# A change to a kernel

A Trainium2 kernel in Tile for eight cores. Each change is traced through the code before it is run; then its result is given, and at the end why.

## The inputs

From the reference program:

~~~python
D_MODEL = 1024
BATCH = 1
SEQ = 1024
DEPTH = 2
N_HEADS = 16
N_KV_HEADS = 4
HEAD_DIM = 64
GROUP = N_HEADS // N_KV_HEADS
ATTN_WIDTH = N_HEADS * HEAD_DIM
KV_WIDTH = N_KV_HEADS * HEAD_DIM
WINDOW = 128
BLOCK = 128
ATTN_IN = 2 * ATTN_WIDTH + 2 * KV_WIDTH
POOL_WIDTH = D_MODEL
POOL_WINDOWS = (2, 4, 8, 16)
N_POOL_GROUPS = len(POOL_WINDOWS)
POOL_GC = POOL_WIDTH // N_POOL_GROUPS
POOL_IN = 2 * POOL_WIDTH
N_MIXERS = 2
N_A = (DEPTH + 1) // 2
N_B = DEPTH // 2
EPS = 1e-6
DEPTH_2 = 1
GRID_W = 64
N_META = 16
NA_HEADS = 8
NA_HEAD_DIM = 64
NA_WIDTH = NA_HEADS * NA_HEAD_DIM
NA_WIN_H = 8
NA_WIN_W = 16
HG_HEADS = 4
HG_DK = 128
HG_DV = 128
HG_KDIM = HG_HEADS * HG_DK
HG_VDIM = HG_HEADS * HG_DV
HG_CHUNK = 16
D_FF = 4 * D_MODEL
IN_SPLIT = (NA_WIDTH, NA_WIDTH, NA_WIDTH,
            HG_KDIM, HG_KDIM, HG_KDIM, HG_VDIM, HG_VDIM,
            D_MODEL, D_MODEL)
IN_COLS = sum(IN_SPLIT)
_drawn_inputs = setup_float32
def setup_float32(seed=0):
    out = dict(first_inputs(seed))
    for name, value in second_inputs(seed + 1).items():
        if name != "x":
            out[name + "_2"] = value
    return out
def setup_float32(seed=0):
    import zlib
    import numpy as np
    out = dict(_drawn_inputs(seed))
    spreads = {}
    factors = {'attn_sinks': 8.0, 'hg_norm_2': 3.246, 'na_rpb_2': 8.0, 'hg_lb_logits_2': 3.477}
    for name, (base, spread) in spreads.items():
        noise = np.random.default_rng([zlib.crc32(name.encode()), seed]).standard_normal(out[name].shape)
        drawn = base * np.exp(spread * noise) if base else spread * noise
        out[name] = __import__('jax').numpy.asarray(drawn.astype(out[name].dtype))
    for name, factor in factors.items():
        out[name] = (out[name] * factor).astype(out[name].dtype)
    return out
def setup_inputs():
    return {k: jnp.asarray(v).astype(jnp.bfloat16) for k, v in setup_float32(0).items()}
~~~

## The kernel

This version passes the check below. Parts that the changes do not touch are left out, as marked.

~~~python
import ml_dtypes
import numpy as np
import concourse.bass as bass
import concourse.tile as tile
from concourse import mybir
from concourse.kernels.custom_comms.mesh import (
    tile_mesh_allgather_device,
    tile_mesh_alltoall_device,
)
BF = mybir.dt.bfloat16
F32 = mybir.dt.float32
U16 = mybir.dt.uint16
ACT = mybir.ActivationFunctionType
ALU = mybir.AluOpType
AX = mybir.AxisListType
G = [list(range(8))]
EPS = 1e-6
NEG = -1e30
NRING = 10
T2 = 17
T4 = 9
LEVELS = (1, 2, 4, 8, 16, 32, 64)
def input_shard_spec():
    return {}
def _consts():
# ... lines 26 to 52 left out
    for hh in range(2):
# ... lines 54 to 68 left out
    for h in (16, 8, 4, 2, 1):
        same = (i // (2 * h)) == (j // (2 * h))
        lv.append(same & (i % (2 * h) < h) & (j % (2 * h) >= h))
        lv.append(same & (i % (2 * h) >= h) & (j % (2 * h) < h))
    lv.append(np.broadcast_to(i == j, (128, 32)))
    c["lvl"] = np.ascontiguousarray(np.stack(lv, 1).astype(np.uint16))
    return c
def kernel(tc, ins, outs):
    nc = tc.nc
    v, s, pe, gp, sy = nc.vector, nc.scalar, nc.tensor, nc.gpsimd, nc.sync
    C = {k: nc.inline_tensor(a, name="cst_" + k) for k, a in _consts().items()}
    pid = nc.partition_id()
    lo, hi = slice(0, 64), slice(64, 128)
    import contextlib
    with contextlib.ExitStack() as ctx:
        P = lambda name, bufs: ctx.enter_context(tc.sbuf_pool(name=name, bufs=bufs))
        cp = P("const", 1)
        wp = P("weights", NRING)
        ap = P("act", 1)
        sp = P("small", 3)
        psum = ctx.enter_context(tc.psum_pool(name="psum", bufs=6))
        psumt = ctx.enter_context(tc.psum_pool(name="psumt", bufs=2))
        dpool = ctx.enter_context(tc.tile_pool(name="dram", bufs=1, space=bass.MemoryType.DRAM))
        ctx.enter_context(nc.allow_non_contiguous_dma(reason="per-core columns and small tables"))
        ctx.enter_context(tc.manual_schedule())
        def mm_bank():
            return psum.tile([128, 512], F32, name="mm", tag="mm")
        def tr_bank():
            return psumt.tile([128, 1024], BF, name="tr", tag="tr")
        def t2(name, shape=(128, 8, 128), dt=BF):
            return ap.tile(list(shape), dt, name=name, tag="t2", bufs=T2)
        def t4(name, shape=(128, 1024), dt=F32):
            return ap.tile(list(shape), dt, name=name, tag="t4", bufs=T4)
        def wtile():
            return wp.tile([128, 8, 512], BF, name="w", tag="w")
        def kpn(src, p=128):
            return src.rearrange("(k p) n -> p k n", p=p)
        def wload(src, c0, n=512):
            t = wtile()
            sy.dma_start(out=t[:, :, :n], in_=kpn(src[:, c0 : c0 + n]))
            return t
        X = ins["x"][0]
# ... lines 111 to 113 left out
        ident = cp.tile([128, 128], BF, name="ident")
        s.dma_start(out=ident[:], in_=C["ident"][:])
        zt = ap.tile([23, 64], BF, name="zt")
        gp.memset(zt[:], 0.0)
        s.dma_start(out=zt[4:19, 17:48], in_=ins["na_rpb_2"][0, bass.ds(pid, 1)].rearrange("o a b -> (o a) b"))
        rows = cp.tile([44, 128], BF, name="rows")
        s.dma_start(out=rows[0:16], in_=ins["norm_g"][:].rearrange("i (k p) -> (i k) p", p=128))
        swa = cp.tile([128, 512], BF, name="swa")
        s.dma_start(
            out=swa[:].rearrange("p (a n) -> p a n", a=2),
            in_=C["swa"][bass.ds(pid, 1)].rearrange("o p n -> p o n").to_broadcast([128, 2, 256]),
        )
        mhalf = cp.tile([128, 4], F32, name="mhalf")
        gp.memset(mhalf[:], -0.5)
        CT = dpool.tile([3, 16, 23, 32], BF, name="CT")
        def row_load(i, vec):
            n = 4 if i == 5 else 8
            sy.dma_start(out=rows[8 * i : 8 * i + n], in_=vec.rearrange("(k p) -> k p", p=128))
        W1 = ins["attn_w_in"][0]
        W2 = ins["pool_w_in"][0]
        WI = ins["w_in_2"][0]
        w_kv = wload(W1, 1024)
        sink = cp.tile([128, 16], BF, name="sink")
# ... lines 137 to 144 left out
        bands = cp.tile([128, 4, 128], BF, name="bands")
        sy.dma_start(out=bands[:], in_=C["bands"][bass.ds(pid, 1)].rearrange("o p g n -> (o p) g n"))
        halo = cp.tile([128, 4, 16], BF, name="halo")
# ... lines 148 to 151 left out
        lbl = ap.tile([128, 2], BF, name="lbl")
# ... lines 153 to 160 left out
        fg = cp.tile([128, 1024], BF, name="fg")
        sy.dma_start(out=fg[:], in_=ins["final_g"][:].partition_broadcast(128))
        w_o2 = [wload(ins["pool_w_out"][0], 0), wload(ins["pool_w_out"][0], 512)]
        nab = cp.tile([128, 6, 384], BF, name="nab")
        def bias_rows(hh):
            for rl in range(8):
                d0 = 4 + rl - 4 * hh
                gp.dma_start(
                    out=nab[rl * 16 : rl * 16 + 16, hh * 3 : hh * 3 + 3, :].rearrange("p c (a b) -> p c a b", a=12),
                    in_=CT[:, :, d0 : d0 + 12, :].rearrange("c p a b -> p c a b"),
                )
        gT = cp.tile([128, 44], F32, name="gT")
        gcol = {}
        def put_gcol(r0, r1, names):
            tb = tr_bank()
            pe.transpose(tb[:, 0:r1], rows[0:r1], ident[0:r1, 0:r1])
            v.tensor_copy(gT[:, r0:r1], tb[:, r0:r1])
            for i, name in enumerate(names):
                gcol[name] = gT[:, r0 + 8 * i : r0 + 8 * i + (4 if name == "hg" else 8)]
        def sq(parts, n=128, eng="s"):
            ss = sp.tile([128, 2], F32, name="ss", tag="ss", bufs=4)
            for i, a in enumerate(parts):
                junk = sp.tile([128, 1024], BF, name="junk", tag="junk", bufs=1)
                w = a.shape[-1]
                if eng == "s":
                    s.activation(junk[:n, 0:w], a, ACT.Square, scale=1.0 / 32, accum_out=ss[:n, i : i + 1])
                else:
                    v.scalar_tensor_tensor(junk[:n, 0:w], a, 1.0 / 1024, a, ALU.mult, ALU.mult, accum_out=ss[:n, i : i + 1])
            return ss
        def rstd(ss, n=128, parts=2):
            if parts == 1:
                v.tensor_scalar(ss[:n, 0:1], ss[:n, 0:1], EPS, None, ALU.add)
            else:
                v.tensor_scalar(ss[:n, 0:1], ss[:n, 0:1], ss[:n, 1:2], EPS, ALU.add, ALU.add)
            if parts == 3:
                v.tensor_tensor(ss[:n, 0:1], ss[:n, 0:1], ss[:n, 2:3], ALU.add)
            r = sp.tile([128, 1], F32, name="r", tag="r", bufs=4)
            gp.tensor_tensor(r[:n], ss[:n, 0:1], mhalf[:n, 0:1], ALU.pow)
            return r
        halves = [slice(0, 512), slice(512, 1024)]
        def to_T(src, r, gname, out3, n=128, split=True):
            h = scaled(src, r, n, split)
            transposed(h, gname, out3, n)
        def scaled(src, r, n=128, split=True):
            h = sp.tile([128, 1024], BF, name="h", tag="h", bufs=2)
            v.tensor_scalar(h[:n, halves[0]], src[:, halves[0]], r[:n], None, ALU.mult)
            if split:
                s.activation(h[:n, halves[1]], src[:, halves[1]], ACT.Copy, scale=r[:n])
            else:
                v.tensor_scalar(h[:n, halves[1]], src[:, halves[1]], r[:n], None, ALU.mult)
            return h
        def transposed(h, gname, out3, n=128):
            tbs = [tr_bank(), tr_bank()]
            for k in range(8):
                pe.transpose(tbs[k // 4][:, (k % 4) * n : (k % 4) * n + n], h[:n, k * 128 : (k + 1) * 128], ident[:n, :n])
            for i in range(2 if n < 128 else 1):
                v.tensor_tensor(
                    out3[:, 4 * i : 4 * i + 4], tbs[i][:, 0 : 4 * n].rearrange("p (k n) -> p k n", k=4),
                    gcol[gname][:, 4 * i : 4 * i + 4, None].to_broadcast([128, 4, n]), ALU.mult,
                )
            if n == 128:
                for k in range(4):
                    s.activation(out3[:, 4 + k], tbs[1][:, k * n : k * n + n], ACT.Copy, scale=gcol[gname][:, 4 + k : 5 + k])
        def silu2(dst, src, n=512):
            th = sp.tile([128, 512], F32, name="th", tag="th", bufs=2)
            s.activation(th[:, :n], src, ACT.Tanh, scale=0.5)
            v.scalar_tensor_tensor(dst, th[:, :n], 1.0, src, ALU.add, ALU.mult)
# ... lines 228 to 242 left out
        kTs = [ap.tile([128, 2, 256], BF, name=f"kT{i}", tag="t2", bufs=T2) for i in range(2)]
# ... lines 244 to 258 left out
        flat = lambda t: t.rearrange("p j n -> p (j n)")
        def proj_T(w, hx):
            b = mm_bank()
            for j in range(4):
                for k in range(8):
                    pe.matmul(b[:, j * 128 : j * 128 + 128], w[:, k, j * 128 : j * 128 + 128], hx[:, k, :], start=k == 0, stop=k == 7)
            return b
        hO = hT[:, :, 128:256]
        def q_evac(c, b):
            s.activation(flat(qT[:, 4 * c : 4 * c + 4, :]), b[:], ACT.Copy, scale=0.125)
        nsink = cp.tile([128, 16], F32, name="nsink")
        v.tensor_scalar(nsink[:], sink[:], -1.0, None, ALU.mult)
        st = {}
        def att_m(u):
            c, two = divmod(u, 2)
            ll = slice(64 * two, 64 * two + 64)
            nm = sp.tile([128, 4], F32, name="nm", tag="nm")
# ... lines 276 to 289 left out
            es = sp.tile([128, 4], F32, name="es", tag="es")
            v.tensor_tensor(es[:], nm[:], hs, ALU.subtract)
            st[u] = banks, nm, es
        def att_e(u):
            banks, nm, es = st[u]
            pr = sp.tile([128, 4, 256], BF, name="pr", tag="pr", bufs=2)
            den = sp.tile([128, 4], F32, name="den", tag="den")
            for i in range(4):
                s.activation(pr[:, i], banks[i // 2][:, (i % 2) * 256 : (i % 2) * 256 + 256], ACT.Exp, bias=nm[:, i : i + 1], accum_out=den[:, i : i + 1])
            s.activation(es[:], es[:], ACT.Exp)
            st[u] = pr, den, es
        def att_n(u):
            pr, den, es = st[u]
            v.tensor_tensor(den[:], den[:], es[:], ALU.add)
            rd = sp.tile([128, 4], F32, name="rd", tag="rd")
            v.reciprocal(rd[:], den[:])
            for j in range(4):
                v.tensor_scalar(pr[:, j], pr[:, j], rd[:, j : j + 1], None, ALU.mult)
        def att_t(u):
            pr = st[u][0]
            tb = tr_bank()
            for j in range(4):
                for b in range(2):
                    pe.transpose(tb[:, (2 * j + b) * 128 : (2 * j + b) * 128 + 128], pr[:, j, b * 128 : b * 128 + 128], ident[:])
            pts = sp.tile([128, 1024], BF, name="pts", tag="pts", bufs=2)
            v.tensor_copy(pts[:], tb[:])
            st[u] = pts
# ... lines 317 to 330 left out
        def att_y(c):
            v.scalar_tensor_tensor(flat(yT[:, 4 * c : 4 * c + 4, :]), st["ob"][:], 0.5, flat(szT[:, 4 * c : 4 * c + 4, :]), ALU.mult, ALU.mult)
# ... lines 333 to 359 left out
        PC = [(0, slice(0, 512)), (1, slice(512, 768)), (1, slice(768, 1024))]
        def cols_mm(xT, w, ks, banks, i):
            n, cs = PC[i]
            o = slice(cs.start - 512 * n, cs.stop - 512 * n)
            for k in ks:
                pe.matmul(banks[i][:, o], xT[:, k, :], w[n][:, k, o], start=k == 0, stop=k == 7)
            return i, cs, banks[i][:, o]
        def first_half(xT, w):
            banks = [mm_bank() for _ in PC]
            for i in range(3):
                cols_mm(xT, w, range(4), banks, i)
            return banks
        def second_half(xT, w, banks):
            for i in range(3):
                yield cols_mm(xT, w, range(4, 8), banks, i)
        def square(src, dst):
            junk = sp.tile([128, 1024], BF, name="junk", tag="junk", bufs=1)
            s.activation(junk[:, 0 : src.shape[-1]], src, ACT.Square, scale=1.0 / 32, accum_out=dst)
# ... lines 378 to 385 left out
        ss_x1 = sp.tile([128, 4], F32, name="ss_x1", tag="ss1")
        for i, cs, b in second_half(yT, w_o1, x1_banks):
# ... lines 388 to 392 left out
        lb = ap.tile([128, 4], F32, name="lb")
# ... lines 394 to 407 left out
        amT = ap.tile([128, 8, 16], BF, name="amT")
# ... lines 409 to 413 left out
        def after(d, trigger):
            tc.add_manual_dep(
                d.ins, trigger.ins.name,
                mybir.DependencyInfo(mybir.DependencyClass.Sync, mybir.DependencyReason.DATA),
                reason="the gather goes first",
            )
        wtp = ap.tile([128, 8, 768], BF, name="wtp", tag="t12", bufs=1)
# ... lines 421 to 434 left out
        jrev = cp.tile([128, 128], BF, name="jrev")
        sy.dma_start(out=jrev[:], in_=C["jrev"][:])
        lvl = cp.tile([128, 11, 32], U16, name="lvl")
        sy.dma_start(out=lvl[:], in_=C["lvl"][:])
        nfg = cp.tile([128, 1024], BF, name="nfg")
# ... lines 440 to 443 left out
        for c in range(2):
            spz = t2("spz", (128, 4, 128))
            zb = proj_T(w_pz[c], h1T)
            if c == 0:
# ... lines 448 to 454 left out
                hh16 = sp.tile([128, 8, 16], F32, name="hh16", tag="hh16", bufs=1)
# ... lines 456 to 474 left out
        ss1 = sp.tile([128, 4], F32, name="ss1", tag="ss1")
        ss2 = sp.tile([128, 4], F32, name="ss2", tag="ss2")
# ... lines 477 to 487 left out
        ra = sp.tile([128, 1], F32, name="ra", tag="ra")
        gp.tensor_tensor(ra[:], ss2[:, 0:1], mhalf[:, 0:1], ALU.pow)
        rx = sp.tile([128, 1], F32, name="rx", tag="rx")
# ... lines 491 to 500 left out
        x3 = t4("x3")
# ... lines 502 to 504 left out
        sgh = t2("sgh", (128, 4, 128))
        v.scalar_tensor_tensor(sgh[:], sgT[:], 0.5, gcol["hg"][:, :, None].to_broadcast([128, 4, 128]), ALU.mult, ALU.mult)
        NT = 1040
        u_ = t4("u_", (128, NT))
        nak = t2("nak", (64, NT))
        ivm = ap.tile([16, 128], BF, name="ivm")
        nvm = ap.tile([16, 64], BF, name="nvm")
# ... lines 512 to 523 left out
        first = []
        def wload2(out, src):
            h = out.shape[1] // 2
            d = sy.dma_start(out=out[:, 0:h], in_=src[:, 0:h])
            sy.dma_start(out=out[:, h:], in_=src[:, h:])
            if not first:
                after(d, trig)
                first.append(d)
        def full(src, c0):
            t = wtile()
            wload2(t[:], kpn(src[:, c0 : c0 + 512]))
            return t
        rows4 = lambda t: t[:].rearrange("p a b -> p (a b)").rearrange("p (k n) -> p k n", k=4)
        w_hg = wtile()
        wload2(rows4(w_hg), kpn(ins["w_hg_out_2"][0]))
        w_na = []
        for n in range(2):
            t = wtile()
            wload2(t[0:64], kpn(ins["w_na_out_2"][0][:, 512 * n : 512 * n + 512], 64))
            w_na.append(t)
        w_ow = [full(ins["w_o_2"][0], 512 * n) for n in range(2)]
        w_up = [full(ins["w_up_2"][0], 512 * n) for n in range(8)]
        w_dn = []
        for n in range(8):
# ... lines 548 to 550 left out
        naq, qq, iv = t2("naq", (64, 1024)), t2("qq", (128, 1024)), t2("iv")
        def tp(m0, half):
            b = mm_bank()
            for k in range(8):
                pe.matmul(b[:], wtp[:, k, m0 : m0 + 128], aTp[k // 2][:, 4 * half : 4 * half + 4, k % 2, :], start=k == 0, stop=k == 7)
            return b
# ... lines 557 to 569 left out
        for half in range(2):
            th = sp.tile([128, 512], F32, name="th", tag="th", bufs=2)
# ... lines 572 to 574 left out
        def tot_of(h):
            n0 = 0 if h <= 8 else 16
            tot = tots[h]
            tv = tot[:, n0 // h :].rearrange("p (b two) -> p b two", two=2) if h > 1 else tot[:].rearrange("p (b two) -> p b two", two=2)
            return tv
        def next_tot(h):
            tv = tot_of(h)
            nb = tv.shape[1]
            nt = ap.tile([128, nb], F32, name=f"tot{h}")
            v.tensor_tensor(nt[:, :, None], tv[:, :, 0:1], tv[:, :, 1:2], ALU.mult)
            tots[2 * h] = nt
        def nv_windows(half):
            b3 = bq[half][hi, :].rearrange("p (a r c) -> p a r c", r=4, c=64)
            for g in range(4):
                s.copy(nvw[half][hi, :, g], b3[:, :, :, W0[g] : W0[g] + 32])
        for half in range(2):
            cs = halves[half]
            v.scalar_tensor_tensor(qq[lo, cs], ths[half][lo], 1.0, bq[half][lo, :], ALU.add, ALU.mult)
            gp.tensor_copy(qq[hi, cs], qq[lo, cs])
        for half in range(2):
            cs = halves[half]
            c0 = 16 + 512 * half
            zs = slice(0 if half == 0 else c0, c0 + 512)
            ps = slice(c0, c0 + 512)
            bz = tp(128, half)
            s.activation(u_[:, ps], bz[:], ACT.Tanh, scale=0.5)
            v.tensor_scalar(F[:, zs], u_[:, zs], lb[:, 1:2], lb[:, 2:3], ALU.mult, ALU.add)
            gp.tensor_tensor(Px[lo, ps], qq[lo, cs], F[lo, ps], ALU.mult)
            s.activation(Px[hi, zs], u_[hi, zs], ACT.Identity, scale=lb[hi, 3:4], bias=lb[hi, 1:2])
            v.tensor_tensor(Sx[hi, ps], qq[hi, cs], F[hi, ps], ALU.mult)
            v.tensor_scalar(Sx[lo, zs], u_[lo, zs], lb[lo, 3:4], lb[lo, 1:2], ALU.mult, ALU.add)
            if half == 0:
                nv_windows(0)
                nv_windows(1)
        next_tot(1)
        q3 = qq[:].rearrange("p (c t) -> p c t", c=8)
        k3 = kk[:].rearrange("p (c t) -> p c t", c=8)
        def kk_copy():
            s.activation(kk[:], u_[:, 16:], ACT.Identity, scale=lb[:, 3:4], bias=lb[:, 1:2])
        def qk(half):
            lev["qk"] = tp(0, half)
        def qk_out(half):
            cs = halves[half]
            b = lev["qk"]
            s.activation(
                naq[:, cs].rearrange("p (g r c) -> p r g c", g=4, r=8),
                b[lo, :].rearrange("p (r g c) -> p r g c", g=4, r=8), ACT.Copy, scale=0.125,
            )
            s.copy(nak[:, 16 + 512 * half : 528 + 512 * half], b[hi, :])
        def ivs(half):
            b = lev["iv"] = mm_bank()
            for j in range(4):
                for k in range(8):
                    pe.matmul(b[:, j * 128 : j * 128 + 128], aTp[k // 2][:, 4 * half + j, k % 2, :], wtp[:, k, 384:512], start=k == 0, stop=k == 7)
        def iv_out(half):
            s.copy(flat(iv[:, 4 * half : 4 * half + 4, :]), lev["iv"][:])
        At, KsT, Qin = t2("At"), t2("KsT"), t2("Qin")
        Ac = ap.tile([128, 8, 32], BF, name="Ac", tag="t1", bufs=1)
        kmT = ap.tile([64, 16], BF, name="kmT")
        lev = {}
        def level(h):
            n0 = 0 if h <= 8 else 16
            nb = (NT - n0) // (2 * h)
            fl = lambda t: t[:, n0:].rearrange("p (b two h) -> p b two h", two=2, h=h)
            T = t2(f"T{h}", (128, NT))
            if h < 64:
                v.tensor_copy(fl(T)[:, :, 0], fl(Sx)[:, :, 0])
                s.copy(fl(T)[:, :, 1], fl(Px)[:, :, 1])
            tv = tot_of(h)
            e1, e0 = (tv[:, :, t : t + 1].to_broadcast([128, nb, h]) for t in (1, 0))
            if h < 64:
                gp.tensor_tensor(fl(Px)[:, :, 1], fl(Px)[:, :, 1], e0, ALU.mult)
                v.tensor_tensor(fl(Sx)[:, :, 0], fl(Sx)[:, :, 0], e1, ALU.mult)
            else:
                f3 = lambda t: t.rearrange("p c (two h) -> p c two h", two=2)
                Ko, Qo = f3(KsT[:]), f3(Qin[:])
                gp.tensor_tensor(Qo[lo, :, 1], fl(Px)[lo, :, 1], e0[lo], ALU.mult)
                s.copy(Ko[lo, :, 1], fl(Sx)[lo, :, 1])
                s.copy(Ko[hi, :, 0], fl(Px)[hi, :, 0])
                v.tensor_tensor(Ko[lo, :, 0], fl(Sx)[lo, :, 0], e1[lo], ALU.mult)
                v.tensor_tensor(Ko[hi, :, 1], fl(Px)[hi, :, 1], e0[hi], ALU.mult)
                v.tensor_copy(fl(T)[:, :, 0], fl(Sx)[:, :, 0])
                s.copy(fl(T)[:, :, 1], fl(Px)[:, :, 1])
            if 1 < h < 64:
                next_tot(h)
            if h == 8:
                v.tensor_copy(kmT[:], Sx[lo, 0:16])
            lev[h] = T
        def q_in():
            fl = lambda t: t[:, 16:].rearrange("p (b two h) -> p b two h", two=2, h=64)
            e1 = tot_of(64)[:, :, 1:2].to_broadcast([128, 8, 64])
            Qo = Qin[:].rearrange("p c (two h) -> p c two h", two=2)
            v.tensor_tensor(Qo[hi, :, 0], fl(Sx)[hi, :, 0], e1[hi], ALU.mult)
            s.copy(Qo[hi, :, 1], fl(Sx)[hi, :, 1])
            s.copy(Qo[lo, :, 0], fl(Px)[lo, :, 0])
        def level_mm(h):
            T3 = lev[h][:, 16:].rearrange("p (c t) -> p c t", c=8)
            bf, bb = mm_bank(), mm_bank()
            w = max(h, 32)
            for c in range(8):
                o = slice(c * w, c * w + w)
                for blk in range(128 // (2 * h) if h >= 32 else 4):
                    if h >= 32:
                        r0, r1 = 2 * h * blk, 2 * h * blk + h
                        pe.matmul(bf[r0 : r0 + h, o], T3[lo, c, r0 : r0 + h], T3[lo, c, r1 : r1 + h], start=True, stop=True)
                        pe.matmul(bb[r1 : r1 + h, o], T3[hi, c, r1 : r1 + h], T3[hi, c, r0 : r0 + h], start=True, stop=True)
                    else:
                        r0 = 32 * blk
                        pe.matmul(bf[r0 : r0 + 32, o], T3[lo, c, r0 : r0 + 32], T3[lo, c, r0 : r0 + 32], start=True, stop=True)
                        pe.matmul(bb[r0 : r0 + 32, o], T3[hi, c, r0 : r0 + 32], T3[hi, c, r0 : r0 + 32], start=True, stop=True)
            lev[h] = (bf, bb, w)
        def level_out(h):
            bf, bb, w = lev[h]
            for t, bk in enumerate((bf, bb)):
                b3 = bk[:, 0 : 8 * w].rearrange("p (c n) -> p c n", c=8)
                if h >= 32:
                    for blk in range(64 // h):
                        r = (2 * h * blk, 2 * h * blk + h)
                        (s.copy if t == 0 else v.tensor_copy)(At[r[t] : r[t] + h, :, r[1 - t] : r[1 - t] + h], b3[r[t] : r[t] + h])
                elif h == 1 and t == 0:
                    v.tensor_copy(Ac[:], b3)
                else:
                    n = 2 * (16, 8, 4, 2, 1).index(h) + t
                    v.copy_predicated(Ac[:], lvl[:, n : n + 1, :].to_broadcast([128, 8, 32]), b3)
        def diag_mm():
            b = mm_bank()
            for c in range(8):
                for blk in range(4):
                    r0 = 32 * blk
                    pe.matmul(b[r0 : r0 + 32, c * 32 : c * 32 + 32], k3[:, c, r0 : r0 + 32], q3[:, c, r0 : r0 + 32], start=True, stop=True)
            lev["d"] = b
        def diag_out():
            v.copy_predicated(Ac[:], lvl[:, 10:11, :].to_broadcast([128, 8, 32]), lev["d"][:, 0:256].rearrange("p (c n) -> p c n", c=8))
        def merge():
            for blk in range(4):
                r = slice(32 * blk, 32 * blk + 32)
                (v.tensor_copy, s.copy)[blk % 2](At[r, :, 32 * blk : 32 * blk + 32], Ac[r])
        vw = t2("vw", (128, 4, 4, 64))
        ona = t2("ona", (64, 8, 128))
        k3n = nak[:, 16:].rearrange("p (r c) -> p r c", c=64)
        ona4 = ona[:].rearrange("p s (r c) -> p (s r) c", c=64)
        na = {}
        def na_v():
            tb = tr_bank()
            for rb in range(4):
                for g in range(4):
                    o = (rb * 4 + g) * 64
                    pe.transpose(tb[:, o : o + 64], nvw[rb // 2][hi, rb % 2, g].rearrange("p r c -> p (r c)"), ident[hi, 64:128])
            lev["vw"] = tb
        def vw_out():
            s.copy(vw[:].rearrange("p a b c -> p (a b c)"), lev["vw"][:])
        def na_s(i):
            hh, g = divmod(i, 4)
            cv = (0, 1, 1, 2)[g]
            b = mm_bank()
            lq = naq[:, i * 128 : i * 128 + 128]
            pe.matmul(b[:, 0:384], jrev[:], nab[:, hh * 3 + 2 - cv, :], start=True, stop=False, skip_group_check=True)
            pe.matmul(b[:, 0:384], lq, k3n[:, 4 * hh : 4 * hh + 12, W0[g] : W0[g] + 32], start=False, stop=True, skip_group_check=True)
            pe.matmul(b[:, 384:400], lq, nak[:, 0:16], start=True, stop=True, skip_group_check=True)
            na[i] = b
        def na_e(i):
            b = na[i]
            nm = sp.tile([128, 1], F32, name="nm1", tag="nm1")
            v.tensor_reduce(nm[:], b[:, 0:400], AX.X, ALU.max, negate=True)
            pr = sp.tile([128, 400], BF, name="prn", tag="prn", bufs=3)
            den = sp.tile([128, 1], F32, name="den1", tag="den1")
            s.activation(pr[:], b[:, 0:400], ACT.Exp, bias=nm[:], accum_out=den[:])
            na[i] = pr, den
        def na_n(i):
            pr, den = na[i]
            rd = sp.tile([128, 1], F32, name="rd1", tag="rd1")
            v.reciprocal(rd[:], den[:])
            v.tensor_scalar(pr[:], pr[:], rd[:], None, ALU.mult)
        def na_t(i):
            pr = na[i][0]
            tb = tr_bank()
            for j in range(3):
                pe.transpose(tb[:, j * 128 : j * 128 + 128], pr[:, j * 128 : j * 128 + 128], ident[:])
            pe.transpose(tb[0:16, 384:512], pr[:, 384:400], ident[:])
            na[i] = tb
        def na_c(i):
            tb = na[i]
            pt = sp.tile([128, 512], BF, name="ptn", tag="ptn", bufs=3)
            s.copy(pt[:, 0:384], tb[:, 0:384])
            s.copy(pt[0:16, 384:512], tb[0:16, 384:512])
            na[i] = pt
        def na_o(i):
            hh, g = divmod(i, 4)
            pt = na[i]
            if g == 0:
                na["ob"] = mm_bank()
            ob = na["ob"]
            o = slice(g * 128, g * 128 + 128)
            for j in range(3):
                pe.matmul(ob[lo, o], vw[:, hh + j, g, :], pt[:, j * 128 : j * 128 + 128], start=j == 0, stop=False, skip_group_check=True)
            pe.matmul(ob[lo, o], nvm[:], pt[0:16, 384:512], start=False, stop=True, skip_group_check=True)
            if g == 3:
                o4 = ob[lo].rearrange("p (g r c) -> p r g c", g=4, r=8)
                dst = ona4[:, 8 * hh : 8 * hh + 8, :].rearrange("p r (g c) -> p r g c", g=4)
                (s.copy, v.tensor_copy)[hh](dst, o4)
        tgl = t4("tgl", (128, 8, 2, 128), BF)
        def gate(gi, half):
            lev["g", gi, half] = tp(512 + 128 * gi, half)
        def gate_out(gi, half):
            b = lev["g", gi, half]
            s.activation(tgl[:, 4 * half : 4 * half + 4, gi, :], b[:].rearrange("p (r t) -> p r t", r=4), ACT.Tanh, scale=0.5)
        Kst, Sb, oh = t2("Kst"), t2("Sb"), t2("oh")
        Dc = ap.tile([128, 8], F32, name="Dc")
        km = ap.tile([16, 64], BF, name="km")
        St = t4("St", (128, 8, 128))
        def state_init():
            tot = tots[128] = ap.tile([128, 8], F32, name="tot128")
            t64 = tot_of(64)
            gp.tensor_tensor(tot[:, :, None], t64[:, :, 0:1], t64[:, :, 1:2], ALU.mult)
            gp.tensor_copy(Dc[lo], tot[lo])
            for j in range(8):
                gp.tensor_copy(Dc[hi, j : j + 1], tot[hi, 7 - j : 8 - j])
            gp.memset(St[hi, 0, :], 0.0)
            gp.memset(Sb[hi, 7, :], 0.0)
            tb = tr_bank()
            pe.transpose(tb[0:16, 0:64], kmT[:], ident[lo, 0:64])
            s.copy(km[:], tb[0:16, 0:64])
            b = mm_bank()
            pe.matmul(b[lo, 0:128], km[:], ivm[:], start=True, stop=True)
            s.copy(St[lo, 0, :], b[lo, 0:128])
        def state_t():
            tbs = [tr_bank(), tr_bank()]
            for i, c in enumerate((0, 7, 1, 6, 2, 5, 3, 4)):
                pe.transpose(tbs[i // 4][:, (i % 4) * 128 : (i % 4) * 128 + 128], KsT[:, c, :], ident[:])
            v.tensor_copy(flat(Kst[:, 0:4]), tbs[0][:, 0:512])
            s.copy(flat(Kst[:, 4:8]), tbs[1][:, 0:512])
        def state_u():
            U = [mm_bank(), mm_bank()]
            slot = {0: 0, 7: 1, 1: 2, 6: 3, 2: 4, 5: 5, 3: 6, 4: 7}
            for j in range(7):
                for half, c in ((lo, j), (hi, 7 - j)):
                    pe.matmul(U[j // 4][half, (j % 4) * 128 : (j % 4) * 128 + 128], Kst[:, slot[c], half], iv[:, c, :], start=True, stop=True)
            lev["U"] = U
        def scan(j):
            v.scalar_tensor_tensor(St[:, j + 1, :], St[:, j, :], Dc[:, j : j + 1], lev["U"][j // 4][:, (j % 4) * 128 : (j % 4) * 128 + 128], ALU.mult, ALU.add)
            s.copy(Sb[hi, 6 - j], St[hi, j + 1])
        def state_out():
            bA, bB = mm_bank(), mm_bank()
            for i, c in enumerate((3, 4, 2, 5, 1, 6, 0, 7)):
                b = (bA, bB)[i // 4]
                o = slice((c - 2) * 128, (c - 1) * 128) if i < 4 else slice((c % 4) * 128 if c < 2 else (c - 4) * 128, ((c % 4) + 1) * 128 if c < 2 else (c - 3) * 128)
                pe.matmul(b[:, o], At[:, c, :], iv[:, c, :], start=True, stop=False)
                pe.matmul(b[:, o], Qin[:, c, :], Sb[:, c, :], start=False, stop=True)
            s.activation(flat(oh[:, 2:6, :]), bA[:], ACT.Copy, scale=0.5)
            v.tensor_scalar(flat(oh[:, 0:2, :]), bB[:, 0:256], 0.5, None, ALU.mult)
            v.tensor_scalar(flat(oh[:, 6:8, :]), bB[:, 256:512], 0.5, None, ALU.mult)
        tg = t4("tg", (128, 8, 2, 128), BF)
        onr = t2("onr", (64, 8, 128))
        ohr = t2("ohr")
        a2a = lambda o, i_: tile_mesh_alltoall_device(tc, o, i_, "R P S F -> S P R F", replica_groups=G)
        level(1)
        level_mm(1)
        qk(0)
        kk_copy()
        level(2)
        qk_out(0)
        level_out(1)
        level_mm(2)
        qk(1)
        level(4)
        qk_out(1)
        level_out(2)
        level_mm(4)
        na_s(0)
        na_v()
        level(8)
        vw_out()
        level_out(4)
        level_mm(8)
        ivs(0)
        diag_mm()
        level(16)
        iv_out(0)
        level_out(8)
        level_mm(16)
        ivs(1)
        level(32)
        iv_out(1)
        state_init()
        level_out(16)
        diag_out()
        level_mm(32)
        na_s(1)
        level(64)
        na_e(0)
        state_t()
        level_mm(64)
        gate(0, 0)
        na_e(1)
        q_in()
        state_u()
        merge()
        scan(0)
        na_n(0)
        scan(1)
        na_t(0)
        scan(2)
        s.copy(Sb[lo, 0:4], St[lo, 0:4])
        gate(0, 1)
        scan(3)
        level_out(32)
        scan(4)
        level_out(64)
        scan(5)
        scan(6)
        v.tensor_copy(Sb[lo, 4:8], St[lo, 4:8])
        gate_out(0, 0)
        state_out()
        a2a(ohr[:], oh[:])
        na_c(0)
        gate_out(0, 1)
        na_s(2)
        na_n(1)
        na_t(1)
        for i in range(1, 8):
            na_o(i - 1)
            if i < 7:
                na_e(i + 1)
            if i < 6:
                na_s(i + 2)
            na_c(i)
            if i in (1, 2):
                gate(1, i - 1)
            if i < 7:
                na_n(i + 1)
                na_t(i + 1)
            if i in (1, 2):
                gate_out(1, i - 1)
            if i == 2:
                a2a(tg[:].rearrange("p s g t -> p s (g t)"), tgl[:].rearrange("p s g t -> p s (g t)"))
        na_o(7)
        a2a(onr[:], ona[:])
        bnas = [mm_bank(), mm_bank()]
        for n in range(2):
            for j in range(4):
                o = slice(j * 128, j * 128 + 128)
                for k in range(8):
                    pe.matmul(bnas[n][:, o], w_na[n][0:64, k, o], onr[:, k, :], start=k == 0, stop=k == 7)
        tas = t4("tas", (128, 8, 128))
        for n in range(2):
            v.scalar_tensor_tensor(tas[:, 4 * n : 4 * n + 4], tg[:, 4 * n : 4 * n + 4, 0, :], 1.0, bnas[n][:].rearrange("p (j t) -> p j t", j=4), ALU.add, ALU.mult)
        o4 = t2("o4", (128, 4, 128), F32)
        ohr4 = ohr[:].rearrange("p (h two) n -> p h two n", two=2)
        v.tensor_tensor(o4[:], ohr4[:, :, 0], ohr4[:, :, 1], ALU.add)
        ssq = sp.tile([128, 4], F32, name="ssq", tag="ssq")
        for i in range(4):
            junk = sp.tile([128, 1024], BF, name="junk", tag="junk", bufs=1)
            s.activation(junk[:, 0:128], o4[:, i], ACT.Square, scale=128**-0.5, accum_out=ssq[:, i : i + 1])
        rq = sp.tile([128, 4], F32, name="rq", tag="rq")
        v.tensor_scalar(ssq[:], ssq[:], EPS, None, ALU.add)
        gp.tensor_tensor(rq[:], ssq[:], mhalf[:], ALU.pow)
        og = t2("og", (128, 512))
        for i in range(4):
            v.tensor_scalar(og[:, i * 128 : i * 128 + 128], o4[:, i], rq[:, i : i + 1], None, ALU.mult)
        tb = tr_bank()
        for i in range(4):
            pe.transpose(tb[:, i * 128 : i * 128 + 128], og[:, i * 128 : i * 128 + 128], ident[:])
        ogT = t2("ogT", (128, 4, 128))
        v.tensor_tensor(flat(ogT[:]), tb[:, 0:512], flat(sgh[:]), ALU.mult)
        mixT = t2("mixT")
        w_hgv = rows4(w_hg)
        for n in range(2):
            bh = mm_bank()
            for j in range(4):
                o = slice(j * 128, j * 128 + 128)
                for k in range(4):
                    pe.matmul(bh[:, o], w_hgv[:, k, 512 * n + j * 128 : 512 * n + j * 128 + 128], ogT[:, k, :], start=k == 0, stop=k == 3)
            tb_ = sp.tile([128, 4, 128], F32, name="tb_", tag="th", bufs=2)
            v.scalar_tensor_tensor(tb_[:], tg[:, 4 * n : 4 * n + 4, 1, :], 1.0, bh[:].rearrange("p (j t) -> p j t", j=4), ALU.add, ALU.mult)
            v.tensor_tensor(mixT[:, 4 * n : 4 * n + 4], tas[:, 4 * n : 4 * n + 4], tb_[:], ALU.add)
        x4 = t4("x4")
        ss4 = sp.tile([128, 2], F32, name="ss4", tag="ss4")
        for n in range(2):
            ns = halves[n]
            b = mm_bank()
            for k in range(8):
                pe.matmul(b[:], mixT[:, k, :], w_ow[n][:, k, :], start=k == 0, stop=k == 7)
            v.scalar_tensor_tensor(x4[:, ns], b[:], 0.5, x3[:, ns], ALU.mult, ALU.add)
        mT = t2("mT")
        to_T(x4[:], rstd(sq([x4[:, a] for a in halves])), "nm", mT[:])
        hid = ap.tile([128, 32, 128], BF, name="hid", tag="t12", bufs=1)
        for n in range(8):
            b = proj_T(w_up[n], mT)
            rl = sp.tile([128, 512], F32, name="rl", tag="th", bufs=2)
            s.activation(rl[:], b[:], ACT.Relu)
# ... lines 965 to 987 left out
~~~

## The check

Each version is built for the chip and then run in the instruction-level simulator with its race detector on. The run must end, and the outputs must be finite and agree with the reference within bounds. A version can fail by a data race, a semaphore race, a deadlock, NaN or inf, wrong values, a read of memory that it has not written, or a refusal by the build. The simulator fills memory that was never written with NaN and refuses most reads of bytes that still belong to an earlier tile. Tile gives a tile its slot at its first write; tiles of one tag take their slots in the order in which the code first writes them, while other ready work may be reordered; a deadlock over slots is found when the kernel is built. The race detector takes semaphore waits and drains, with what follows from them, as order. Queue order serves between TensorE's matmuls and transposes, except in the row-tile case below; on another engine it does not order a compute instruction's write after an earlier compute instruction's read, whatever the distance. It also counts as data races, when nothing orders them, two engines on one PSUM bank and 32-partition quadrant, reads included; two matmuls from different row tiles of one tiling mode into one bank and quadrant; and two Pool instructions in which different Q7 cores both read or both write the same 16 partitions, the cores being counted from each operand's start partition. A wait on an engine's compute instruction covers its earlier compute instructions. Most reads of SBUF or PSUM bytes last written under another tensor's name are refused, padding included.

## Change 1, to the kernel above

~~~diff
--- before.py
+++ after.py
@@ -72,6 +72,10 @@
         lv.append(same & (i % (2 * h) >= h) & (j % (2 * h) < h))
     lv.append(np.broadcast_to(i == j, (128, 32)))
     c["lvl"] = np.ascontiguousarray(np.stack(lv, 1).astype(np.uint16))
+    par = np.zeros((8, 128, 2), np.float32)
+    for r in range(8):
+        par[r, :, r % 2] = 1.0
+    c["par"] = par
     return c
 def kernel(tc, ins, outs):
     nc = tc.nc
@@ -123,6 +127,8 @@
             out=swa[:].rearrange("p (a n) -> p a n", a=2),
             in_=C["swa"][bass.ds(pid, 1)].rearrange("o p n -> p o n").to_broadcast([128, 2, 256]),
         )
+        parity = cp.tile([128, 2], F32, name="parity")
+        s.dma_start(out=parity[:], in_=C["par"][bass.ds(pid, 1)].rearrange("o p n -> (o p) n"))
         mhalf = cp.tile([128, 4], F32, name="mhalf")
         gp.memset(mhalf[:], -0.5)
         CT = dpool.tile([3, 16, 23, 32], BF, name="CT")
@@ -536,11 +542,9 @@
         rows4 = lambda t: t[:].rearrange("p a b -> p (a b)").rearrange("p (k n) -> p k n", k=4)
         w_hg = wtile()
         wload2(rows4(w_hg), kpn(ins["w_hg_out_2"][0]))
-        w_na = []
-        for n in range(2):
-            t = wtile()
-            wload2(t[0:64], kpn(ins["w_na_out_2"][0][:, 512 * n : 512 * n + 512], 64))
-            w_na.append(t)
+        w_na = wtile()
+        w_nav = rows4(w_na)
+        wload2(w_nav, kpn(ins["w_na_out_2"][0]))
         w_ow = [full(ins["w_o_2"][0], 512 * n) for n in range(2)]
         w_up = [full(ins["w_up_2"][0], 512 * n) for n in range(8)]
         w_dn = []
@@ -591,6 +595,7 @@
             cs = halves[half]
             v.scalar_tensor_tensor(qq[lo, cs], ths[half][lo], 1.0, bq[half][lo, :], ALU.add, ALU.mult)
             gp.tensor_copy(qq[hi, cs], qq[lo, cs])
+        nv_windows(0)
         for half in range(2):
             cs = halves[half]
             c0 = 16 + 512 * half
@@ -604,7 +609,6 @@
             v.tensor_tensor(Sx[hi, ps], qq[hi, cs], F[hi, ps], ALU.mult)
             v.tensor_scalar(Sx[lo, zs], u_[lo, zs], lb[lo, 3:4], lb[lo, 1:2], ALU.mult, ALU.add)
             if half == 0:
-                nv_windows(0)
                 nv_windows(1)
         next_tot(1)
         q3 = qq[:].rearrange("p (c t) -> p c t", c=8)
@@ -612,22 +616,22 @@
         def kk_copy():
             s.activation(kk[:], u_[:, 16:], ACT.Identity, scale=lb[:, 3:4], bias=lb[:, 1:2])
         def qk(half):
-            lev["qk"] = tp(0, half)
+            lev["qk", half] = tp(0, half)
         def qk_out(half):
             cs = halves[half]
-            b = lev["qk"]
+            b = lev["qk", half]
             s.activation(
                 naq[:, cs].rearrange("p (g r c) -> p r g c", g=4, r=8),
                 b[lo, :].rearrange("p (r g c) -> p r g c", g=4, r=8), ACT.Copy, scale=0.125,
             )
             s.copy(nak[:, 16 + 512 * half : 528 + 512 * half], b[hi, :])
         def ivs(half):
-            b = lev["iv"] = mm_bank()
+            b = lev["iv", half] = mm_bank()
             for j in range(4):
                 for k in range(8):
                     pe.matmul(b[:, j * 128 : j * 128 + 128], aTp[k // 2][:, 4 * half + j, k % 2, :], wtp[:, k, 384:512], start=k == 0, stop=k == 7)
         def iv_out(half):
-            s.copy(flat(iv[:, 4 * half : 4 * half + 4, :]), lev["iv"][:])
+            s.copy(flat(iv[:, 4 * half : 4 * half + 4, :]), lev["iv", half][:])
         At, KsT, Qin = t2("At"), t2("KsT"), t2("Qin")
         Ac = ap.tile([128, 8, 32], BF, name="Ac", tag="t1", bufs=1)
         kmT = ap.tile([64, 16], BF, name="kmT")
@@ -709,8 +713,9 @@
             for blk in range(4):
                 r = slice(32 * blk, 32 * blk + 32)
                 (v.tensor_copy, s.copy)[blk % 2](At[r, :, 32 * blk : 32 * blk + 32], Ac[r])
-        vw = t2("vw", (128, 4, 4, 64))
-        ona = t2("ona", (64, 8, 128))
+        vw = [t2(f"vw{i}", (128, 2, 4, 128)) for i in range(2)]
+        nvm2 = ap.tile([16, 128], BF, name="nvm2")
+        ona = t2("ona", (128, 8, 128))
         k3n = nak[:, 16:].rearrange("p (r c) -> p r c", c=64)
         ona4 = ona[:].rearrange("p s (r c) -> p (s r) c", c=64)
         na = {}
@@ -722,7 +727,12 @@
                     pe.transpose(tb[:, o : o + 64], nvw[rb // 2][hi, rb % 2, g].rearrange("p r c -> p (r c)"), ident[hi, 64:128])
             lev["vw"] = tb
         def vw_out():
-            s.copy(vw[:].rearrange("p a b c -> p (a b c)"), lev["vw"][:])
+            v4 = lev["vw"][:].rearrange("p (a b c) -> p a b c", a=4, b=4)
+            for i in range(2):
+                for t in range(2):
+                    s.activation(vw[i][:, :, :, 64 * t : 64 * t + 64], v4[:, 2 * i : 2 * i + 2], ACT.Copy, scale=parity[:, t : t + 1])
+            for t in range(2):
+                s.activation(nvm2[:, 64 * t : 64 * t + 64], nvm[:], ACT.Copy, scale=parity[0:16, t : t + 1])
         def na_s(i):
             hh, g = divmod(i, 4)
             cv = (0, 1, 1, 2)[g]
@@ -766,10 +776,10 @@
             ob = na["ob"]
             o = slice(g * 128, g * 128 + 128)
             for j in range(3):
-                pe.matmul(ob[lo, o], vw[:, hh + j, g, :], pt[:, j * 128 : j * 128 + 128], start=j == 0, stop=False, skip_group_check=True)
-            pe.matmul(ob[lo, o], nvm[:], pt[0:16, 384:512], start=False, stop=True, skip_group_check=True)
+                pe.matmul(ob[:, o], vw[(hh + j) // 2][:, (hh + j) % 2, g, :], pt[:, j * 128 : j * 128 + 128], start=j == 0, stop=False, skip_group_check=True)
+            pe.matmul(ob[:, o], nvm2[:], pt[0:16, 384:512], start=False, stop=True, skip_group_check=True)
             if g == 3:
-                o4 = ob[lo].rearrange("p (g r c) -> p r g c", g=4, r=8)
+                o4 = ob[:].rearrange("p (g r c) -> p r g c", g=4, r=8)
                 dst = ona4[:, 8 * hh : 8 * hh + 8, :].rearrange("p r (g c) -> p r g c", g=4)
                 (s.copy, v.tensor_copy)[hh](dst, o4)
         tgl = t4("tgl", (128, 8, 2, 128), BF)
@@ -824,139 +834,143 @@
             v.tensor_scalar(flat(oh[:, 0:2, :]), bB[:, 0:256], 0.5, None, ALU.mult)
             v.tensor_scalar(flat(oh[:, 6:8, :]), bB[:, 256:512], 0.5, None, ALU.mult)
         tg = t4("tg", (128, 8, 2, 128), BF)
-        onr = t2("onr", (64, 8, 128))
+        onr = t2("onr")
+        onp = t2("onp", (128, 4, 128))
         ohr = t2("ohr")
         a2a = lambda o, i_: tile_mesh_alltoall_device(tc, o, i_, "R P S F -> S P R F", replica_groups=G)
-        level(1)
-        level_mm(1)
-        qk(0)
-        kk_copy()
-        level(2)
-        qk_out(0)
-        level_out(1)
-        level_mm(2)
-        qk(1)
-        level(4)
-        qk_out(1)
-        level_out(2)
-        level_mm(4)
-        na_s(0)
-        na_v()
-        level(8)
-        vw_out()
-        level_out(4)
-        level_mm(8)
-        ivs(0)
-        diag_mm()
-        level(16)
-        iv_out(0)
-        level_out(8)
-        level_mm(16)
-        ivs(1)
-        level(32)
-        iv_out(1)
-        state_init()
-        level_out(16)
-        diag_out()
-        level_mm(32)
-        na_s(1)
-        level(64)
-        na_e(0)
-        state_t()
-        level_mm(64)
-        gate(0, 0)
-        na_e(1)
-        q_in()
-        state_u()
-        merge()
-        scan(0)
-        na_n(0)
-        scan(1)
-        na_t(0)
-        scan(2)
-        s.copy(Sb[lo, 0:4], St[lo, 0:4])
-        gate(0, 1)
-        scan(3)
-        level_out(32)
-        scan(4)
-        level_out(64)
-        scan(5)
-        scan(6)
-        v.tensor_copy(Sb[lo, 4:8], St[lo, 4:8])
-        gate_out(0, 0)
-        state_out()
-        a2a(ohr[:], oh[:])
-        na_c(0)
-        gate_out(0, 1)
-        na_s(2)
-        na_n(1)
-        na_t(1)
-        for i in range(1, 8):
-            na_o(i - 1)
-            if i < 7:
-                na_e(i + 1)
-            if i < 6:
-                na_s(i + 2)
-            na_c(i)
-            if i in (1, 2):
-                gate(1, i - 1)
-            if i < 7:
-                na_n(i + 1)
-                na_t(i + 1)
-            if i in (1, 2):
-                gate_out(1, i - 1)
-            if i == 2:
-                a2a(tg[:].rearrange("p s g t -> p s (g t)"), tgl[:].rearrange("p s g t -> p s (g t)"))
-        na_o(7)
-        a2a(onr[:], ona[:])
-        bnas = [mm_bank(), mm_bank()]
-        for n in range(2):
-            for j in range(4):
-                o = slice(j * 128, j * 128 + 128)
-                for k in range(8):
-                    pe.matmul(bnas[n][:, o], w_na[n][0:64, k, o], onr[:, k, :], start=k == 0, stop=k == 7)
-        tas = t4("tas", (128, 8, 128))
-        for n in range(2):
-            v.scalar_tensor_tensor(tas[:, 4 * n : 4 * n + 4], tg[:, 4 * n : 4 * n + 4, 0, :], 1.0, bnas[n][:].rearrange("p (j t) -> p j t", j=4), ALU.add, ALU.mult)
+        ohr4 = ohr[:].rearrange("p (h two) n -> p h two n", two=2)
+        onr4 = onr[:].rearrange("p (h two) n -> p h two n", two=2)
         o4 = t2("o4", (128, 4, 128), F32)
-        ohr4 = ohr[:].rearrange("p (h two) n -> p h two n", two=2)
-        v.tensor_tensor(o4[:], ohr4[:, :, 0], ohr4[:, :, 1], ALU.add)
         ssq = sp.tile([128, 4], F32, name="ssq", tag="ssq")
-        for i in range(4):
-            junk = sp.tile([128, 1024], BF, name="junk", tag="junk", bufs=1)
-            s.activation(junk[:, 0:128], o4[:, i], ACT.Square, scale=128**-0.5, accum_out=ssq[:, i : i + 1])
         rq = sp.tile([128, 4], F32, name="rq", tag="rq")
-        v.tensor_scalar(ssq[:], ssq[:], EPS, None, ALU.add)
-        gp.tensor_tensor(rq[:], ssq[:], mhalf[:], ALU.pow)
-        og = t2("og", (128, 512))
-        for i in range(4):
-            v.tensor_scalar(og[:, i * 128 : i * 128 + 128], o4[:, i], rq[:, i : i + 1], None, ALU.mult)
-        tb = tr_bank()
-        for i in range(4):
-            pe.transpose(tb[:, i * 128 : i * 128 + 128], og[:, i * 128 : i * 128 + 128], ident[:])
-        ogT = t2("ogT", (128, 4, 128))
-        v.tensor_tensor(flat(ogT[:]), tb[:, 0:512], flat(sgh[:]), ALU.mult)
-        mixT = t2("mixT")
+        og, ogT = t2("og", (128, 512)), t2("ogT", (128, 4, 128))
+        tbs = t4("tbs", (128, 8, 128))
         w_hgv = rows4(w_hg)
-        for n in range(2):
+        def hg_sum():
+            v.tensor_tensor(o4[:], ohr4[:, :, 0], ohr4[:, :, 1], ALU.add)
+            for i in range(4):
+                junk = sp.tile([128, 1024], BF, name="junk", tag="junk", bufs=1)
+                s.activation(junk[:, 0:128], o4[:, i], ACT.Square, scale=128**-0.5, accum_out=ssq[:, i : i + 1])
+            v.tensor_scalar(ssq[:], ssq[:], EPS, None, ALU.add)
+            gp.tensor_tensor(rq[:], ssq[:], mhalf[:], ALU.pow)
+        def hg_norm():
+            for i in range(4):
+                v.tensor_scalar(og[:, i * 128 : i * 128 + 128], o4[:, i], rq[:, i : i + 1], None, ALU.mult)
+            tb = tr_bank()
+            for i in range(4):
+                pe.transpose(tb[:, i * 128 : i * 128 + 128], og[:, i * 128 : i * 128 + 128], ident[:])
+            v.tensor_tensor(flat(ogT[:]), tb[:, 0:512], flat(sgh[:]), ALU.mult)
+        def hg_proj(n):
             bh = mm_bank()
             for j in range(4):
                 o = slice(j * 128, j * 128 + 128)
                 for k in range(4):
                     pe.matmul(bh[:, o], w_hgv[:, k, 512 * n + j * 128 : 512 * n + j * 128 + 128], ogT[:, k, :], start=k == 0, stop=k == 3)
-            tb_ = sp.tile([128, 4, 128], F32, name="tb_", tag="th", bufs=2)
-            v.scalar_tensor_tensor(tb_[:], tg[:, 4 * n : 4 * n + 4, 1, :], 1.0, bh[:].rearrange("p (j t) -> p j t", j=4), ALU.add, ALU.mult)
-            v.tensor_tensor(mixT[:, 4 * n : 4 * n + 4], tas[:, 4 * n : 4 * n + 4], tb_[:], ALU.add)
+            v.scalar_tensor_tensor(tbs[:, 4 * n : 4 * n + 4], tg[:, 4 * n : 4 * n + 4, 1, :], 1.0, bh[:].rearrange("p (j t) -> p j t", j=4), ALU.add, ALU.mult)
+        hg_steps = {4: hg_sum, 5: hg_norm, 6: lambda: hg_proj(0), 7: lambda: hg_proj(1)}
+        qk(0)
+        qk(1)
+        level(1)
+        qk_out(0)
+        ivs(0)
+        level_mm(1)
+        level(2)
+        qk_out(1)
+        level_out(1)
+        ivs(1)
+        level_mm(2)
+        level(4)
+        iv_out(0)
+        level_out(2)
+        na_v()
+        gate(0, 0)
+        level_mm(4)
+        level(8)
+        iv_out(1)
+        level_out(4)
+        gate_out(0, 0)
+        gate(0, 1)
+        level_mm(8)
+        level(16)
+        kk_copy()
+        level_out(8)
+        na_s(0)
+        level_mm(16)
+        diag_mm()
+        gate(1, 0)
+        level(32)
+        vw_out()
+        level_out(16)
+        diag_out()
+        gate_out(0, 1)
+        level_mm(32)
+        level(64)
+        na_e(0)
+        state_t()
+        gate_out(1, 0)
+        level_out(32)
+        level_mm(64)
+        state_u()
+        state_init()
+        na_s(1)
+        q_in()
+        na_n(0)
+        na_t(0)
+        merge()
+        scan(0)
+        scan(1)
+        scan(2)
+        s.copy(Sb[lo, 0:4], St[lo, 0:4])
+        level_out(64)
+        scan(3)
+        scan(4)
+        na_s(2)
+        scan(5)
+        scan(6)
+        v.tensor_copy(Sb[lo, 4:8], St[lo, 4:8])
+        na_e(1)
+        na_c(0)
+        state_out()
+        a2a(ohr[:], oh[:])
+        gate(1, 1)
+        for i in range(8):
+            if i + 3 < 8:
+                na_s(i + 3)
+            if i + 2 < 8:
+                na_e(i + 2)
+            if i + 1 < 8:
+                na_n(i + 1)
+                na_t(i + 1)
+            if i:
+                na_c(i)
+            na_o(i)
+            if i == 0:
+                gate_out(1, 1)
+                a2a(tg[:].rearrange("p s g t -> p s (g t)"), tgl[:].rearrange("p s g t -> p s (g t)"))
+            if i in hg_steps:
+                hg_steps[i]()
+        a2a(onr[:], ona[:])
+        v.tensor_tensor(onp[:], onr4[:, :, 0], onr4[:, :, 1], ALU.add)
+        mixT = t2("mixT")
         x4 = t4("x4")
-        ss4 = sp.tile([128, 2], F32, name="ss4", tag="ss4")
+        x4_banks = [mm_bank() for _ in PC]
         for n in range(2):
-            ns = halves[n]
-            b = mm_bank()
-            for k in range(8):
-                pe.matmul(b[:], mixT[:, k, :], w_ow[n][:, k, :], start=k == 0, stop=k == 7)
-            v.scalar_tensor_tensor(x4[:, ns], b[:], 0.5, x3[:, ns], ALU.mult, ALU.add)
+            bn = mm_bank()
+            for j in range(4):
+                o = slice(j * 128, j * 128 + 128)
+                for k in range(4):
+                    pe.matmul(bn[:, o], w_nav[:, k, 512 * n + j * 128 : 512 * n + j * 128 + 128], onp[:, k, :], start=k == 0, stop=k == 3)
+            tas = sp.tile([128, 4, 128], F32, name="tas", tag="th", bufs=2)
+            v.scalar_tensor_tensor(tas[:], tg[:, 4 * n : 4 * n + 4, 0, :], 1.0, bn[:].rearrange("p (j t) -> p j t", j=4), ALU.add, ALU.mult)
+            v.tensor_tensor(mixT[:, 4 * n : 4 * n + 4], tas[:], tbs[:, 4 * n : 4 * n + 4], ALU.add)
+        for i in range(3):
+            cols_mm(mixT, w_ow, range(4), x4_banks, i)
+        ss4 = sp.tile([128, 4], F32, name="ss4", tag="ss1")
+        for i, cs, b in second_half(mixT, w_ow, x4_banks):
+            v.scalar_tensor_tensor(x4[:, cs], b, 0.5, x3[:, cs], ALU.mult, ALU.add)
+            square(x4[:, cs], ss4[:, i : i + 1])
         mT = t2("mT")
-        to_T(x4[:], rstd(sq([x4[:, a] for a in halves])), "nm", mT[:])
+        to_T(x4[:], rstd(ss4, parts=3), "nm", mT[:])
         hid = ap.tile([128, 32, 128], BF, name="hid", tag="t12", bufs=1)
         for n in range(8):
             b = proj_T(w_up[n], mT)
~~~

### Trace

1. Hunks in order.
   - `_consts`: new float32 table `par` [8,128,2], one column set to 1 by rank parity.
   - `kernel`: new const tile `parity` [128,2] F32, filled by DMA.
   - `w_na`: two ring tiles, each half filled, become one, viewed as [128,4,1024].
   - `nv_windows(0)` moves ahead of the `bz` loop.
   - `lev["qk"]` and `lev["iv"]` become keyed by half.
   - `vw` becomes two t2 tiles [128,2,4,128]; new `nvm2` [16,128]; `ona` and `onr` grow to 128 partitions; new t2 tile `onp`.
   - `vw_out` scales by parity; `na_o` writes all 128 rows of `ob`.
   - The HG tail becomes closures, with `tbs` in t4.
   - The step order is rewritten, which moves mm and tr bank lifetimes.
   - The tail takes `tas` from tag "th", `x4_banks`, and `ss4` in tag "ss1" with `parts=3`.
   - Lines 491–500 and 557–569 are left out, so the tags of `Px`, `Sx`, `F`, `kk`, `nvw` and `aTp` are unseen.

2. Does the padded head output still multiply the right weight rows? `par[r, :, r % 2] = 1.0`, so core r keeps its 64 value columns in columns 64·(r%2) onward and zeros in the others. `ob[:, o]` then has that head in one 64-partition half. After the all-to-all, `onr[:, k, :]` is source rank k; the old `w_na[n][0:64, k, o]` paired rank k with rows 64k. `onp[:, h]` adds ranks 2h and 2h+1: partitions 0–63 are head 2h, 64–127 head 2h+1. `kpn(...)` with p=128 gives row 128k+p, which is 64·(2k) for the low half and 64·(2k+1) for the high half. For h=3, heads 6 and 7 meet rows 384–511 of 512. Each sum adds an exact zero, so no rounding is new.

3. Is the weight view legal? `rows4` turns 8·512=4096 elements into k=4, n=1024, and the source is [128,4,1024]. `wload2` splits at 4//2=2. The closed view is the one `w_hg` has. The ring has 10 slots: `w_hg`, `w_na`, two `w_ow`, six `w_up`; `w_up[6]` waits for `w_hg`, released by `hg_proj(1)`, which needs no later weight.

4. Who writes the bytes `vw_out` reads? `parity` is filled by its DMA over 128 partitions. `lev["vw"]` gets 16 transposes of 64 columns, filling all 1024. Destination `vw[i][:, :, :, 64t:64t+64]` is [128,2,4,64], and so is `v4[:, 2i:2i+2]`. Both t values for both i fill both tiles completely. `nvm` is filled in unseen lines before any step runs, since the old `na_o` used it as an operand; `nvm2` gets both halves. A [P,1] scale on Copy is legal: the Trainium skill's ScalarE page allows per-partition pointer scale, and SBUF or PSUM inputs. `parity[0:16]` matches `nvm`'s 16 partitions.

5. `na_o` indices: hh+j runs 0..3; `(hh+j)//2`, `%2` gives (0,0) for the first trip and (1,1) for hh=1, j=2. Stationary is [128,128], and for the meta keys [16,128] against `pt[0:16, 384:512]`. Output is 128 partitions × 128 columns of one bank. Four groups run one after another, each with start at j=0. Does a later start ruin an earlier group? The Trainium skill's PSUM page says `first_mm` clears bits, not data, and the earlier group is already finished.

6. Moved `nv_windows(0)`: it reads `bq[0][hi]`, complete when the preceding vector instruction reads `bq`. `nv_windows(1)` stays. `na_v` comes later than both.

7. Do the six mm banks suffice? Live counts after each call:
   - qk(0), qk(1): 2; qk_out(0): 1; ivs(0): 2; level_mm(1): 4.
   - qk_out(1), level_out(1): 1; ivs(1): 2; level_mm(2): 4; iv_out(0), level_out(2): 1.
   - gate(0,0): 2; level_mm(4): 4; iv_out(1), level_out(4), gate_out(0,0): 0.
   - gate(0,1): 1; level_mm(8): 3; level_out(8): 1; na_s(0): 2; level_mm(16): 4; diag_mm: 5; gate(1,0): 6.
   - level_out(16), diag_out, gate_out(0,1): 2; level_mm(32): 4; na_e(0), gate_out(1,0), level_out(32): 0.
   - level_mm(64): 2; state_u: 4; state_init: 5 then 4; na_s(1): 5; level_out(64): 3; scan(3) releases U[0]; na_s(2), later state_out: 3.
   - Loop i=0: scores 2 and 3, gate, `ob`: at most 4. i=6: score 7 gone through `na_e(7)` at i=5, `ob` and `bh`: 2.
   - Tail: one `bn` at a time up to 2, plus three x4 banks: 5.
   The maximum is exactly 6, so no allocation waits on a later evacuation.

8. The two tr banks. `na_v`'s bank stays live until `vw_out`, with no other tr bank between. `state_t` takes two and empties both. `na_t(0)` is emptied by `na_c(0)` before the loop. At i=1, tiles 1 and 2 are both live, then `na_c(1)` frees one. At i=5, tile 6 plus `hg_norm`'s bank make 2, after `na_c(5)`. That count closes at its limit.

9. Order of data in the new sequence.
   - `kk_copy` follows level(16) and precedes `diag_mm`; nothing in the levels writes `u_`.
   - `state_init` follows level(64): `kmT` comes from level(8), `tots[64]` from level(32). `Dc` and `St[:,0]` precede scan(0).
   - `state_u` reads `Kst` from `state_t` and `iv` after both `iv_out`.
   - `level_out(32)` precedes `merge`; their blocks of `At` are disjoint. `level_out(64)`, `q_in` and all scans precede `state_out`.
   - All four gate outputs precede the `tg` exchange, the last at i=0 directly before it.
   - `hg_sum` at i=4 follows the `ohr` exchange; `hg_proj` at i=6 and 7 follows `tg`.

10. Small rings. At trip i, `na_e(i+2)` writes a third-back `prn`; only pr(i+1) is live, since pr(i) ended at `na_t(i)`. `ptn` has one live. "th" tiles keep 2048 bytes. `ss4` in "ss1" is [128,4], as its tag-mates.

11. Could the 17 t2 slots lock up? Taking `aTp` (4) and even `Px`, `Sx` as t2: at `Sb`'s first write there are sgh, nak, naq, 4 aTp, iv, 2 vw, Qin, At, Kst, Px, Sx, Sb = 16, with KsT and T64 already read by earlier PE work. `oh` comes after Px, Sx and Kst are released. `gate(1,1)` releases `aTp` earlier than the old loop did. No wait points at later work on these counts, though the unseen tags limit them. t4: x3, u_, F, Px, Sx, tgl, St stay at 7 or fewer if nothing older is held; u_ ends at `kk_copy`.

12. Pool neighbours. Level(64)'s `Qin[lo]` reads tot64 from partition 0 with cores 0–3; `state_init` then reads it from partition 0 across all, so each 16-partition group keeps its core. The copies from `tot[hi]` start at 64 and follow a write, a tracked dependency.

13. Tail: `PC` gives columns 0:512 of `w_ow[0]` and 0:256, 256:512 of `w_ow[1]`, each in its own bank, k 0–3 then 4–7, start only at k=0. `square` writes columns 0, 1, 2 of `ss4`; `rstd(parts=3)` sums precisely those with EPS once. Scale 1/32 squared is 1/1024, as before.

14. Space: new bytes are `nvm2` (256) and `parity` (8 before padding), less the "ss4" tag. The total cannot be formed from the printed lines; growth is small.

15. Weighing: no certain fault was met. The riskiest new access is the 128-row `ob` and its exchange; it closes with `onp = onr4[:, :, 0] + onr4[:, :, 1]` and both parity halves written in `vw_out`. Remaining doubt lies in slots whose tags are unseen. The forecast is a pass.

Verdict before the run: it passes the check (chance of passing: 79 in 100).

### Result

The version passed the check.

## Why change 1 passed

A near version deadlocked:

~~~text
concourse.bass_interp.DeadlockException: Deadlock detected!
Tile w_1106 (needed by I-1107, InstDMACopy from kernel.py::533) is waiting for a slot of tag 'w' (without tag= or offset=, a tile's tag is its name) of pool 'weights' (bufs=10); all of that tag's slots are held by w_1076, w_1079, w_1082, w_1085, w_1088, w_1091, w_1094, w_1097, w_1100, w_1103.
Tile mm_1877 (needed by I-1878, InstMatmult from kernel.py::741) is waiting for a slot of tag 'mm' (without tag= or offset=, a tile's tag is its name) of pool 'psum' (bufs=6); all of that tag's slots are held by mm_1587, mm_1775, mm_1800, mm_1801, mm_1859, mm_1860.
[cut]
~~~

From that version to this one:

~~~diff
--- before.py
+++ after.py
@@ -903,20 +903,19 @@
         level_out(16)
         diag_out()
+        gate_out(0, 1)
         level_mm(32)
         level(64)
         na_e(0)
         state_t()
+        gate_out(1, 0)
+        level_out(32)
         level_mm(64)
-        na_s(1)
         state_u()
         state_init()
-        gate_out(0, 1)
-        na_s(2)
+        na_s(1)
         q_in()
-        merge()
-        na_e(1)
         na_n(0)
         na_t(0)
-        level_out(32)
+        merge()
         scan(0)
         scan(1)
@@ -926,9 +925,10 @@
         scan(3)
         scan(4)
+        na_s(2)
         scan(5)
         scan(6)
         v.tensor_copy(Sb[lo, 4:8], St[lo, 4:8])
+        na_e(1)
         na_c(0)
-        gate_out(1, 0)
         state_out()
         a2a(ohr[:], oh[:])
~~~

The place that decides is the six-slot `mm` ring. After `gate(1, 0)` it is full: two gate banks, `na_s(0)`, two from `level_mm(16)` and `diag_mm`'s one. `level_out(16)`, `diag_out()` and `gate_out(0, 1)`, moved up from after `state_init()`, leave two before `level_mm(32)` makes four. Then `na_e(0)`, `gate_out(1, 0)` and `level_out(32)` bring the count to zero. So `level_mm(64)`, `state_u()`, `state_init()` and `na_s(1)` reach only five.

The near version ran `level_mm(64)` with both gate banks and both `level_mm(32)` banks unread. That makes six, and `na_s(1)` asked for a seventh. The message fits: `mm_1587` and `mm_1775` are likely the gates, `mm_1800`/`mm_1801` and `mm_1859`/`mm_1860` the two levels, and `mm_1877` likely `na_s(1)`. `gate_out(0, 1)` came after `state_init()`, whose `s.copy(km[:], ...)` needs a TensorE transpose queued behind the stuck matmul. `level_out(32)` came later still. The wait of `w_1106` is likely a consequence: its ten holders fit `w_hg`, `w_na`, two `w_ow` and six `w_up`, and `w_hg` is freed only by `hg_proj`.

The deciding rule, from the check and the message, is that a tile waits for a slot and such a cycle is found at build. Nothing of the near version reached a chip.

The trace in hindsight. The forecast was right. Step 7 decided it: its bank-by-bank count, with a peak of six after `gate(1, 0)`, zero before `level_mm(64)` and five after `na_s(1)`, agrees with the code on recount. Step 3's ring count also agrees with the ten holders of tag `w` in the near message. Step 11 rested on a guess at the tags of `aTp`, `Px` and `Sx`, and step 4 took the fill of `nvm` from left-out lines. The finished build settles the doubt over slots for this version, and the pass settles that read in the simulator only; a chip run is not run.

To carry over. When the hand-written order of steps over a small PSUM ring changes, count the live banks after every call and check that the evacuation that frees each new bank's slot does not queue, on its own engine, behind work that needs the waiting matmul.
